# A change to a kernel

A Trainium2 kernel in raw Bass. Each change is traced through the code before it is run; then its result is given, and at the end why.

## The inputs

From the reference program:

~~~python
D_MODEL = 1024
BATCH = 1
SEQ = 256
DEPTH = 1
N_MIXERS = 2
D_RNN = 1280
LRU_BLOCKS = 16
LRU_BLOCK_W = D_RNN // LRU_BLOCKS
CONV_W = 4
LRU_C = 8.0
N_HEADS = 16
N_KV_HEADS = 4
HEAD_DIM = 64
GROUP = N_HEADS // N_KV_HEADS
WINDOW = 128
ATT_BLOCK = WINDOW
Q_DIM = N_HEADS * HEAD_DIM
KV_DIM = N_KV_HEADS * HEAD_DIM
QKV_DIM = Q_DIM + 2 * KV_DIM
N_GROUPS = 4
EXPERTS_PER_GROUP = 8
N_EXPERTS = N_GROUPS * EXPERTS_PER_GROUP
TOP_K = 2
D_EXPERT = 512
MOE_BLOCK = 128
ALPHA = (2 * DEPTH) ** 0.25
BETA = (8 * DEPTH) ** -0.25
LN_EPS = 1e-5
N_REC_LAYERS = (DEPTH + N_MIXERS - 1) // N_MIXERS
N_ATT_LAYERS = DEPTH // N_MIXERS
DEPTH_2 = 2
ALPHA_2 = (2 * DEPTH_2) ** 0.25
BETA_2 = (8 * DEPTH_2) ** -0.25
N_A = (DEPTH_2 + 1) // 2
N_B = DEPTH_2 // 2
D_FF = 2816
ML_HEADS = 4
ML_DQK = D_MODEL // (2 * ML_HEADS)
ML_DV = D_MODEL // ML_HEADS
ML_QK = ML_HEADS * ML_DQK
ML_PROJ = 2 * ML_QK + 2 * D_MODEL + 4 * ML_HEADS
CHUNK = 64
N_Q_HEADS = D_MODEL // HEAD_DIM
BLOCK = 128
def setup_inputs(seed=0):
    out = dict(first_inputs(seed))
    for name, value in second_inputs(seed + 1).items():
        if name != "x":
            out[name + "_2"] = value
    return out
def setup_inputs(seed=0):
    import zlib
    import numpy as np
    out = dict(_drawn_inputs(seed))
    spreads = {}
    factors = {'rec_conv_b': 2.821,
     'rec_b_r': 34.006,
     'rec_b_i': 26.102,
     'moe_b_group': 4.853,
     'moe_b_expert': 4.93,
     'ml_norm_g_2': 26.488,
     'at_sink_2': 31.648}
    for name, (base, spread) in spreads.items():
        noise = np.random.default_rng([zlib.crc32(name.encode()), seed]).standard_normal(out[name].shape)
        drawn = base * np.exp(spread * noise) if base else spread * noise
        out[name] = __import__('jax').numpy.asarray(drawn.astype(out[name].dtype))
    for name, factor in factors.items():
        out[name] = (out[name] * factor).astype(out[name].dtype)
    return out
~~~

## The kernel

This version passes the check below. Parts that the changes do not touch are left out, as marked.

~~~python
from contextlib import ExitStack
import numpy as np
import concourse.bass as bass
from concourse import mybir
F32 = mybir.dt.float32
F32R = mybir.dt.float32r
I32 = mybir.dt.int32
U32 = mybir.dt.uint32
ALU = mybir.AluOpType
ACT = mybir.ActivationFunctionType
AX_X = mybir.AxisListType.X
P = 128
T = 256
TT = T // P
D = 1024
# ... lines 16 to 22 stand in the diff
C = 64
SLOTS = 2 * T
BLOCKS = T // C
BROWS = NE * 2 * C
ALPHA_2 = 4.0 ** 0.25
FF, FSTEP = 2816, 256
NSTEP = FF // FSTEP
MLH, DQK, DV = 4, 128, 256
NH, HD, NKV = 16, 64, 4
WINDOW = 128
NEG = -1e30
UNIT = 2048
RING = 12
N_LN = 8
SPLIT_NORMS = (1, 3, 4, 6)
class Own:
    def __init__(self, eng, sem):
        self.eng, self.sem, self.n = eng, sem, 0
    def did(self, ins):
        ins.then_inc(self.sem, 1)
        self.n += 1
        return self.n
    def then(self, ins):
        self.eng.wait_ge(self.sem, self.did(ins))
def build(nc, A, out, dbg=None, stages=99):
    ctx = ExitStack()
    with ctx:
        def sb(name, shape, dt=F32):
            return ctx.enter_context(nc.sbuf_tensor(name, shape, dt))
        def sem(name):
            return ctx.enter_context(nc.semaphore(name))
        ring = sb("ring", [P, RING, UNIT])
        arena_at = nc.sbuf_base
        arena = sb("arena", [P, 6 * UNIT])
        split = [[nc.alloc_sbuf_tensor_at(f"split_{kind}_{part}", [P, UNIT], F32R,
                                          offset=arena_at + (2 * j + i) * UNIT * 4)
                  for i, part in enumerate(("hi", "lo"))] for j, kind in enumerate("gud")]
        x_tok = sb("x_tok", [P, TT, D])
        xT = sb("xT", [P, KT, T])
        parts_at = nc.sbuf_base
        x_parts = sb("x_parts", [P, 2 * KT * T])
        x_hi, x_lo = [nc.alloc_sbuf_tensor_at(f"x_{part}", [P, KT, T], F32R, offset=parts_at + i * KT * T * 4)
                      for i, part in enumerate(("hi", "lo"))]
        h_hi = sb("h_hi", [P, 2, 2, T], F32R)
        h_lo = sb("h_lo", [P, 2, 2, T], F32R)
        work = sb("work", [P, 4 * T])
        silu = work[:, 0:2 * T].rearrange("p (a t) -> p a t", a=2)
        h_raw = work[:, 2 * T:].rearrange("p (a t) -> p a t", a=2)
        gb_row = sb("gb_row", [P, 2, D])
        ident = sb("ident", [P, P])
        upper = sb("upper", [P, P])
        lower = sb("lower", [P, P])
        strict = sb("strict", [P, P])
# ... lines 76 to 83 stand in the diff
        stats = sb("stats", [P, 2, 2, 6])
        mean_var = sb("mean_var", [P, 2, 2])
        rstd = sb("rstd", [P, 2])
        var_eps = sb("var_eps", [P, 2])
        neg_half = sb("neg_half", [P, 8])
        bank = [ctx.enter_context(nc.psum_tensor(f"bank{i}", [P, HALF], F32)) for i in range(8)]
        landed = [sem(f"landed{i}") for i in range(RING)]
        s_x, s_misc, s_gbrow, s_out = sem("s_x"), sem("s_misc"), sem("s_gbrow"), sem("s_out")
        consts, own_dve, own_pool = sem("consts"), sem("own_dve"), sem("own_pool")
# ... lines 93 to 103 stand in the diff
        recA_used = sem("recA_used")
        if True:
            block = ctx.enter_context(nc.Block())
            g_ln = {}
            for name in ("ln_in", "ln_var", "ln_rstd", "ln_hat", "ln_tr", "ln_evac_act", "ln_evac_dve",
                         "ln_hi", "ln_lo", "ln_tok"):
                g_ln[name] = sem(name)
# ... lines 111 to 123 stand in the diff
            xs = arena[:, 0:KT * 768].rearrange("p (k s) -> p k s", k=KT)
            onehot = arena[:, 6144:7168].rearrange("p (t s) -> p t s", t=TT)
            xe = [arena[:, 7168 + i * 512:7680 + i * 512].rearrange("p (k c) -> p k c", k=KT) for i in range(2)]
            sil_e, h_e = arena[:, 8192:8704], arena[:, 8704:9216]
            hT_e = [arena[:, 9216 + i * 256:9472 + i * 256].rearrange("p (k c) -> p k c", k=4) for i in range(2)]
            y_e = [arena[:, 9728 + i * 512:10240 + i * 512] for i in range(2)]
            rows_b = arena[:, 10752:11776].rearrange("p (v t) -> p v t", v=4)
            rows_diag = arena[:, 8192:9216].rearrange("p (v t j) -> p v t j", v=4, t=TT)
            pick_e = [arena[:, 11776 + i * 256:12032 + i * 256] for i in range(2)]
            route_w = sb("route_w", [P, KT, NG + NE])
            route_b = sb("route_b", [P, NG + NE])
            RT = work
            iota_s = sb("iota_s", [P, SLOTS])
            start_i = sb("start_i", [1, NE + 1], I32)
            s_route, own_sel = sem("s_route"), sem("own_sel")
            sel_tmp = work[:, 0:T]
            def rt(a, *shape):
                n = int(np.prod(shape))
# ... lines 142 to 161 left out
            gates = [rt(688, TT), rt(690, TT)]
            slot_p = rt(692, 1)
            i_8m = rt(724, EPG)
            cmax = rt(732, 1)
            g_e = rt(733, TT, NG)
            v_rank = rt(744, TT, NE)
            v_cnt = rt(808, NE)
            place = rt(840, BLOCKS, NE)
            NXT = [None]
# ... lines 171 to 186 stand in the diff
                        for j in range(6):
                            if wait is not None:
                                wait(j)
                            n = 6 * p + j
                            if j < 4:
                                w = (w1, w3)[j % 2]
                                src = w[bass.ds(e, 1), :, 4 * (j // 2):4 * (j // 2) + 4, :].rearrange("e p k f -> (e p) k f") \
                                    if not isinstance(e, int) else w[e, :, 4 * (j // 2):4 * (j // 2) + 4, :]
                                dst = unit_view(n, 4)
                            else:
                                src = w2[bass.ds(e, 1), :, 2 * (j - 4):2 * (j - 4) + 2, :].rearrange("e p k f -> (e p) k f") \
# ... lines 198 to 206 stand in the diff
                                if j < 4:
                                    sp.wait_ge(mo["ha"] if j < 2 else mo["hb"], 2 * it + p - 1)
                                else:
                                    sp.wait_ge(mo["y"], 2 * it + p - 1)
                            expert_loads(2 * it + p, p, free)
                    sp.wait_ge(mo["start"], 1)
                    over = sp.value_load(start_i[0:1, NE:NE + 1])
                    with sp.If(over > C):
                        overflow_loads(sp)
                later_loads(sp)
                if True:
                    sp.wait_ge(DONE[0], DONE[1])
                    sp.dma_start(out[0].rearrange("(t p) d -> p t d", p=P), x_tok[:]).then_inc(s_out, 16)
                    sp.wait_ge(s_out, 16)
            in2 = [A["ffn_w_in_2"][l, i].rearrange("(k p) n -> p k n", p=P) for l in range(2) for i in range(2)]
            out2 = [A["ffn_w_out_2"][l, i].rearrange("(k p) d -> p k d", p=P) for l in range(2) for i in range(2)]
            ml_in = A["ml_w_in_2"][0].rearrange("(k p) n -> p k n", p=P)
            ml_out = A["ml_w_out_2"][0].rearrange("(k p) d -> p k d", p=P)
            at_in = A["at_w_in_2"][0].rearrange("(k p) n -> p k n", p=P)
            at_out = A["at_w_out_2"][0].rearrange("(k p) d -> p k d", p=P)
            f_lo = [sem(f"ffn_lo_{k}") for k in "gud"]
            f_hi = [sem(f"ffn_hi_{k}") for k in "gud"]
            f_mm = [sem(f"ffn_mm_{k}") for k in "gud"]
            f_silu, f_h, f_hhi, f_hlo = sem("ffn_silu"), sem("ffn_h"), sem("ffn_hhi"), sem("ffn_hlo")
            mx_tr, mx_act, mx_dve, mx_used = sem("mix_turned"), sem("mix_act"), sem("mix_dve"), sem("mix_used")
            ml = {n: sem("ml_" + n) for n in ("gp", "af", "l", "logf", "cum", "diag", "q", "k", "v", "o", "qs", "ks", "vs",
                                              "os", "b", "mask", "s", "nm", "exp", "p", "tr", "pt", "h", "h3", "ve", "rs",
                                              "y", "param", "exp0")}
            at = {n: sem("at_" + n) for n in ("k", "v", "q", "ka", "kd", "vd", "qa", "qd", "s", "nm", "p", "tr", "pt", "o",
                                              "ds", "sum", "oe", "iota")}
            FIRST = UA + UM
            units = []
            at_unit = {}
            def add_ffn(f):
# ... lines 241 to 245 left out
                for kind, s_ in order:
                    at_unit["f", f, kind, s_] = FIRST + len(units)
                    if kind < 2:
                        src, k = in2[f][:, :, kind * FF + s_ * FSTEP:kind * FF + (s_ + 1) * FSTEP], KT
                    else:
                        src, k = out2[f][:, 2 * s_:2 * s_ + 2, :], 2
# ... lines 252 to 278 left out
            def later_loads(sp):
                last = {3: at_unit["f", 0] + 33, 4: at_unit["f", 1], 5: at_unit["f", 2], 6: at_unit["f", 2] + 33,
                        7: at_unit["f", 3], 99: FIRST + len(units)}.get(stages, FIRST)
                for n in range(FIRST, last):
                    k, src, _ = units[n - FIRST]
                    sp.wait_ge(*unit_used(n - RING))
                    sp.dma_start(unit_view(n, k), src).then_inc(landed[n % RING], 16)
            def here(eng, n):
                eng.wait_ge(landed[n % RING], 16 * (n // RING + 1))
            DONE = [G["ln_tok"], 2 * min(stages, N_LN)]
            ov = {n: sem("ov_" + n) for n in ("load", "xe", "h", "silu", "hm", "tr", "hT", "y", "ysb", "sel", "comb")}
# ... lines 290 to 293 left out
            def overflow_loads(sp):
                sp.wait_ge(mo["y"], NE)
                for n, b, e in each_overflow(sp):
                    sp.wait_ge(ov["y"], n + 1)
                    for j in range(6):
                        w = (w1, w3)[j % 2] if j < 4 else w2
                        k0, kn = (4 * (j // 2), 4) if j < 4 else (2 * (j - 4), 2)
                        src = w[bass.ds(e, 1), :, k0:k0 + kn, :].rearrange("e p k f -> (e p) k f")
                        sp.dma_start(unit_view(j, kn), src).then_inc(ov["load"], 16)
            def pool_program(pool):
                own = Own(pool, own_pool)
                for m, v in ((ident, 0.0), (upper, 1.0), (lower, 1.0), (strict, 1.0)):
                    own.then(nc.gpsimd.memset(m[:], v))
                pool_last = own.did(nc.gpsimd.memset(neg_half[:], -0.5))
                nc.gpsimd.memset(ones[:], 1.0).then_inc(consts, 1)
                nc.gpsimd.affine_select(out=ident[:], in_=ident[:], compare_op=ALU.not_equal, fill=1.0, base=0,
# ... lines 310 to 313 left out
                                        pattern=[[-1, P]], channel_multiplier=1).then_inc(consts, 1)
                nc.gpsimd.affine_select(out=strict[:], in_=strict[:], compare_op=ALU.is_gt, fill=0.0, base=0,
                                        pattern=[[1, P]], channel_multiplier=-1).then_inc(consts, 1)
                nc.gpsimd.iota(iota_s[:], pattern=[[1, SLOTS]], base=0, channel_multiplier=0,
                               allow_small_or_imprecise_dtypes=True).then_inc(consts, 1)
                for j in range(2):
                    pool.wait_ge(consts, 6 + j)
                    nc.gpsimd.iota(slot_p[64 * j:64 * j + 64, :], pattern=[[0, 1]], base=0, channel_multiplier=1,
                                   allow_small_or_imprecise_dtypes=True).then_inc(consts, 1)
# ... lines 323 to 333 stand in the diff
                    pool.dma_start(gb_raw[at:at + 8 * rows, :], src.rearrange("s (k p) -> (s k) p", p=P)).then_inc(s_misc, 16)
                pool.dma_start(ng_raw[:], A["ml_norm_g_2"][0].rearrange("(k p) -> k p", p=P)).then_inc(s_misc, 16)
                pool.dma_start(route_w[:, :, 0:NG], A["moe_w_group"][0].rearrange("(k p) n -> p k n", p=P)).then_inc(s_route, 16)
                pool.dma_start(route_w[:, :, NG:], A["moe_w_expert"][0].rearrange("(k p) n -> p k n", p=P)).then_inc(s_route, 16)
                pool.dma_start(route_b[:, 0:NG], A["moe_b_group"][0:1, :].partition_broadcast(P) if False else A["moe_b_group"].broadcast_to((P, NG))).then_inc(s_route, 16)
                pool.dma_start(route_b[:, NG:], A["moe_b_expert"].broadcast_to((P, NE))).then_inc(s_route, 16)
                pool.dma_start(gate_w[:], A["ml_w_in_2"][0].rearrange("(k p) n -> p k n", p=P)[:, :, 3072:3088]).then_inc(ml["param"], 16)
                pool.dma_start(gate_b[:], A["ml_gate_b_2"].broadcast_to((P, 16))).then_inc(ml["param"], 16)
                pool.dma_start(sink[:], A["at_sink_2"].broadcast_to((P, NH))).then_inc(ml["param"], 16)
# ... lines 343 to 352 left out
            def norm_pool(pool, own, L, after=None):
                g_src, b_src, s = (A["ln_g"], A["ln_b"], L) if L < 2 else (A["ln_g_2"], A["ln_b_2"], L - 2)
# ... lines 355 to 358 left out
                for t in range(TT):
                    pool.wait_ge(G["ln_var"], 2 * L + t + 1)
                    nc.gpsimd.tensor_tensor(rstd[:, t:t + 1], var_eps[:, t:t + 1], neg_half[:, 0:1], ALU.pow) \
                        .then_inc(G["ln_rstd"], 1)
                pool.wait_ge(s_gbrow, 32 * (L + 1))
                if L < N_LN - 1:
                    pool.wait_ge(G["ln_tr"], 4 * (L + 1))
                else:
                    pool.wait_ge(G["ln_hat"], 2 * (L + 1))
                if after and after[1]:
                    pool.wait_ge(mo["gath"], KT)
                for t in range(TT):
                    own.then(nc.gpsimd.tensor_tensor(x_tok[:, t, :], x_tok[:, t, :], gb_row[:, 0, :], ALU.mult))
                    nc.gpsimd.tensor_tensor(x_tok[:, t, :], x_tok[:, t, :], gb_row[:, 1, :], ALU.add).then_inc(G["ln_tok"], 1)
                pool.wait_ge(G["ln_tok"], 2 * (L + 1))
            def norm_dve(dve, own, L, alpha, from_psum=True):
                for t in range(TT):
                    if from_psum:
                        dve.wait_ge(G["ln_in"], 2 * L + t + 1)
                        if L > 0 and t == 0:
                            dve.wait_ge(G["ln_tok"], 2 * L)
# ... lines 380 to 385 left out
                    own.then(nc.vector.bn_aggr(mean_var[:, t, :], stats[:, t, :, :].rearrange("p a b -> p (a b)")))
                    nc.vector.tensor_scalar(var_eps[:, t:t + 1], mean_var[:, t, 1:2], EPS, None, ALU.add).then_inc(G["ln_var"], 1)
                for t in range(TT):
                    dve.wait_ge(G["ln_rstd"], 2 * L + t + 1)
                    nc.vector.tensor_scalar(x_tok[:, t, :], x_tok[:, t, :], mean_var[:, t, 0:1], rstd[:, t:t + 1],
                                            ALU.subtract, ALU.mult).then_inc(G["ln_hat"], 1)
                if L < N_LN - 1:
                    norm_evac_dve(dve, L)
            def norm_evac_dve(dve, L):
                for b in (1, 3):
                    dve.wait_ge(G["ln_tr"], 4 * L + b + 1)
                    for k in (2 * b, 2 * b + 1):
                        i = nc.vector.tensor_scalar(xT[:, k, :], bank[4 + b][:, (k % 2) * T:(k % 2) * T + T],
                                                    gbT[:, 8 * L + k:8 * L + k + 1],
                                                    gbT[:, 64 + 8 * L + k:64 + 8 * L + k + 1], ALU.mult, ALU.add)
                    i.then_inc(G["ln_evac_dve"], 1)
                if L in SPLIT_NORMS:
                    n = SPLIT_NORMS.index(L)
                    for b in range(4):
                        dve.wait_ge(G["ln_hi"], 4 * n + b + 1)
                        nc.vector.tensor_tensor(x_lo[:, 2 * b:2 * b + 2, :], xT[:, 2 * b:2 * b + 2, :],
                                                x_hi[:, 2 * b:2 * b + 2, :].bitcast(F32), ALU.subtract).then_inc(G["ln_lo"], 1)
            def norm_evac_act(act, L):
                for b in (0, 2):
                    act.wait_ge(G["ln_tr"], 4 * L + b + 1)
                    for k in (2 * b, 2 * b + 1):
                        i = nc.scalar.activation(xT[:, k, :], bank[4 + b][:, (k % 2) * T:(k % 2) * T + T], ACT.Identity,
                                                 scale=gbT[:, 8 * L + k:8 * L + k + 1],
                                                 bias=gbT[:, 64 + 8 * L + k:64 + 8 * L + k + 1])
                    i.then_inc(G["ln_evac_act"], 1)
                if L in SPLIT_NORMS:
                    for b in range(4):
                        s = G["ln_evac_dve"] if b % 2 else G["ln_evac_act"]
                        act.wait_ge(s, 2 * L + b // 2 + 1)
                        nc.scalar.activation(x_hi[:, 2 * b:2 * b + 2, :], xT[:, 2 * b:2 * b + 2, :], ACT.Copy).then_inc(G["ln_hi"], 1)
            def norm_pe(pe, L):
                for t in range(TT):
                    pe.wait_ge(G["ln_hat"], 2 * L + t + 1)
                    for k in range(KT):
                        i = nc.tensor.transpose(bank[4 + k // 2][:, (k % 2) * T + t * P:(k % 2) * T + t * P + P],
                                                x_tok[:, t, k * P:(k + 1) * P], ident[:])
                        if t == TT - 1 and k % 2:
                            i.then_inc(G["ln_tr"], 1)
# ... lines 429 to 441 stand in the diff
                for k in range(KT):
                    for t in range(TT):
                        i = nc.tensor.transpose(bank[k // 2][:, (k % 2) * T + t * P:(k % 2) * T + t * P + P],
                                                x_tok[:, t, k * P:(k + 1) * P], ident[:])
                    if k % 2:
                        i.then_inc(s_xT0, 1)
# ... lines 448 to 483 stand in the diff
                                i = nc.tensor.matmul(bank[2 * t + hf][:], gelu[:, 2 * g + b, t * P:(t + 1) * P],
                                                     w[:, b, hf * HALF:(hf + 1) * HALF],
                                                     start=(g == 0 and b == 0), stop=(g == GROUPS - 1 and b == 1))
                            if g == GROUPS - 1 and b == 1:
                                i.then_inc(G["ln_in"], 1)
# ... lines 489 to 539 stand in the diff
                            act.wait_ge(r["const"], 3)
                        for gate, th in ((0, th_r), (1, th_i)):
# ... lines 542 to 548 stand in the diff
                        for b in range(2):
                            nb = 2 * q + b
                            i = nc.scalar.activation(th_r[q % 2][:, b, :], th_r[q % 2][:, b, :], ACT.Tanh,
                                                     scale=lam_q[:, 9, nb:nb + 1], bias=lam_q[:, 9, nb:nb + 1])
                        i.then_inc(r["t"], 1)
# ... lines 554 to 575 stand in the diff
                own.then(nc.vector.reciprocal(lam_q[:, 5, :], lam_q[:, 4, :]))
                own.then(nc.vector.tensor_tensor(lam_q[:, 6, :], e, lam_q[:, 5, :], ALU.mult))
                own.then(nc.vector.tensor_tensor(lam_q[:, 7, :], lam_q[:, 6, :], lam_q[:, 6, :], ALU.mult))
                own.then(nc.vector.tensor_scalar(lam_q[:, 8, :], lam_q[:, 7, :], 1.0 / 17, 1.0 / 15, ALU.mult, ALU.add))
                for c in (13, 11, 9, 7, 5, 3, 1):
                    own.then(nc.vector.tensor_tensor(lam_q[:, 8, :], lam_q[:, 8, :], lam_q[:, 7, :], ALU.mult))
                    own.then(nc.vector.tensor_scalar(lam_q[:, 8, :], lam_q[:, 8, :], 1.0 / c, None, ALU.add))
                own.then(nc.vector.tensor_tensor(lam_q[:, 8, :], lam_q[:, 8, :], lam_q[:, 6, :], ALU.mult))
# ... lines 584 to 613 stand in the diff
                        own.then(nc.vector.tensor_scalar(rec_b[s], rec_b[s], 2.0, -1.0, ALU.mult, ALU.add))
                        own.then(nc.vector.tensor_tensor(root[s], root[s], th_i[s], ALU.mult))
                        for b in range(2):
                            i = nc.vector.tensor_tensor_scan(h_b[s][:, b, :], rec_b[s][:, b, :], root[s][:, b, :], 0.0,
                                                             ALU.mult, ALU.add)
                            own.did(i)
                        dve.wait_ge(own_dve, own.n)
                        nc.vector.tensor_tensor(gelu[:, 2 * q:2 * q + 2, :], h_b[s], gelu[:, 2 * q:2 * q + 2, :],
                                                ALU.mult).then_inc(r["y"], 1)
            def moe_pe(pe):
# ... lines 624 to 626 left out
                for t in range(TT):
                    for k in range(KT):
                        i = nc.tensor.matmul(lgp[:, t, :], xT[:, k, t * P:(t + 1) * P], route_w[:, k, :],
# ... lines 630 to 649 left out
                i.then_inc(mo["rows"], 1)
                pe.wait_ge(mo["rows_sb"], 2)
                pe.wait_ge(mo["h0"], 1)
                def hidden(e, p, count):
                    pe.wait_ge(mo["xe"], e + 1)
                    for k in range(KT):
                        for j in range(2):
                            n = 6 * p + 2 * (k // 4) + j
                            if k % 4 == 0:
                                pe.wait_ge(landed[n], count)
# ... lines 660 to 663 left out
                def down(e, p, count):
                    pe.wait_ge(mo["hT"], e + 1)
                    for k in range(4):
                        n = 6 * p + 4 + k // 2
                        if k % 2 == 0:
                            pe.wait_ge(landed[n], count)
# ... lines 670 to 678 left out
                def combine(e, p, first=False, last=False):
                    pe.wait_ge(mo["ysb"], e + 1)
                    pe.wait_ge(mo["sel"], e + 1)
                    for t in range(TT):
# ... lines 683 to 685 left out
                        if last:
                            i.then_inc(G["ln_in"], 1)
# ... lines 688 to 706 left out
                with pe.If(over > C):
                    pe.sem_inc(ov["y"], 1)
                    pe.sem_inc(ov["h"], 1)
                    pe.sem_inc(ov["comb"], 1)
# ... lines 711 to 737 left out
            def moe_dve(dve, own):
                th = own.then
# ... lines 740 to 780 left out
                nc.vector.tensor_tensor(a12, flat(A1[0]), flat(A1[1]), ALU.add).then_inc(mo["assign"], 1)
# ... lines 782 to 810 left out
                for k in range(1, KT, 2):
                    dve.wait_ge(mo["gath"], k + 1)
                    nc.vector.tensor_scalar(xs[:, k, 0:SLOTS], bank[k][:], gbT[:, k:k + 1], gbT[:, 64 + k:65 + k],
                                            ALU.mult, ALU.add).then_inc(mo["gath_ev"], 1)
# ... lines 815 to 825 left out
                dve.wait_ge(mo["rows"], 1)
# ... lines 827 to 837 left out
                def select_sum(p, s):
                    nc.vector.tensor_tensor(pick_e[p], pick_e[p], sel_tmp, ALU.add).then_inc(s, 1)
# ... lines 840 to 872 left out
            def moe_act(act):
# ... lines 874 to 881 left out
                def gate(e, p):
# ... lines 883 to 933 left out
            def split_act(act, f, kind, s_):
# ... lines 935 to 938 left out
                nc.scalar.activation(split[kind][0][:], unit(n), ACT.Copy).then_inc(f_hi[kind], 1)
# ... lines 940 to 983 left out
            def ffn_pe(pe, f, L):
                n_split = SPLIT_NORMS.index(L)
                def up(kind, s_, c):
                    pe.wait_ge(f_lo[kind], c + 1)
                    for m in range(2):
                        for k in range(KT):
                            if s_ == 0 and kind == 0 and m == 0 and k % 2 == 0:
                                pe.wait_ge(G["ln_lo"], 4 * n_split + k // 2 + 1)
# ... lines 992 to 996 left out
                def down(s_, c, first=False, last=False):
                    pe.wait_ge(f_hlo, c + 1)
                    pe.wait_ge(f_lo[2], c + 1)
                    for k in range(2):
                        for t in range(TT):
# ... lines 1002 to 1006 left out
                            if last and k == 1:
                                i.then_inc(G["ln_in"], 1)
# ... lines 1009 to 1023 left out
                pe.sem_inc(f_mm[2], 1)
# ... lines 1025 to 1064 left out
            def ml_pe(pe):
# ... lines 1066 to 1082 left out
                def rows(u0, banks, s, free):
# ... lines 1084 to 1142 left out
            def branch_out(pe, rows, name, u0, m):
# ... lines 1144 to 1150 left out
                for u in range(4):
# ... lines 1152 to 1154 left out
                    for k in range(2):
                        for t in range(TT):
# ... lines 1157 to 1160 left out
                            if u == 3 and k == 1:
                                i.then_inc(G["ln_in"], 1)
# ... lines 1163 to 1196 left out
            def ml_dve(dve, own):
                th = own.then
# ... lines 1199 to 1264 left out
                def head_norm(h):
# ... lines 1266 to 1272 left out
                    nc.vector.tensor_scalar(ve4, mv4[:, :, 1], EPS, None, ALU.add).then_inc(ml["ve"], 1)
# ... lines 1274 to 1417 left out
            def at_dve(dve, own):
                th = own.then
# ... lines 1420 to 1443 left out
                for h in range(NH):
# ... lines 1445 to 1458 left out
                    if h % 4 == 3:
                        h4 = slice(h - 3, h + 1)
                        dve.wait_ge(at["nm"], h + 1)
                        nc.vector.tensor_tensor(a_ds[:, :, h4], a_nm[:, :, h4], sink[:, h4].unsqueeze(1).broadcast_to((P, TT, 4)),
                                                ALU.add).then_inc(at["ds"], 1)
# ... lines 1464 to 1586 left out
~~~

## The check

Each version is built for the chip and then run in the instruction-level simulator with its race detector on. The run must end, and the outputs must be finite and agree with the reference within bounds. A version can fail by a data race, a semaphore race, a deadlock, NaN or inf, wrong values, a read of memory that it has not written, or a refusal by the build. The simulator fills memory that was never written with NaN and refuses most reads of bytes that still belong to an earlier tile. The race detector takes semaphore waits and drains, with what follows from them, as order. Queue order serves between TensorE's matmuls and transposes, except in the row-tile case below; on another engine it does not order a compute instruction's write after an earlier compute instruction's read, whatever the distance. It also counts as data races, when nothing orders them, two engines on one PSUM bank and 32-partition quadrant, reads included; two matmuls from different row tiles of one tiling mode into one bank and quadrant; and two Pool instructions in which different Q7 cores both read or both write the same 16 partitions, the cores being counted from each operand's start partition. A wait on an engine's compute instruction covers its earlier compute instructions. Most reads of SBUF or PSUM bytes last written under another tensor's name are refused, padding included.

## Change 1, to the kernel above

~~~diff
--- before.py
+++ after.py
@@ -16,7 +16,24 @@
 KT = D // P
 HALF = 512
 D_RNN, NB, BW, CONV = 1280, 16, 80, 4
-GROUPS = NB // 2
+CH = D_RNN // P
+GROUPS = CH // 2
+PERIOD = int(np.lcm(BW, P)) // P
+def gate_tiles():
+    tiles, col = [], 0
+    for c in range(PERIOD):
+        lo, hi, row = c * P, c * P + P, [(c, 0, P)]
+        if lo % BW:
+            row.append((c - 1, 0, -(-(BW - lo % BW) // 32) * 32))
+        if hi % BW:
+            first = (P - hi % BW) // 32 * 32
+            row.append((c + 1, first, P - first))
+        tiles.append([])
+        for a, first, rows in row:
+            tiles[c].append((a, first, rows, col))
+            col += rows
+    return tiles, col
+GATE_TILES, GATE_COLS = gate_tiles()
 ALPHA = 2.0 ** 0.25
 EPS = 1e-5
 NG, EPG, NE, FE = 4, 8, 32, 512
@@ -76,8 +93,8 @@
         ones = sb("ones", [P, P])
         gb_raw = sb("gb_raw", [P, P])
         gbT = sb("gbT", [P, P])
-        misc_raw = sb("misc_raw", [P, BW])
-        misc = sb("misc", [BW, P])
+        misc_raw = sb("misc_raw", [8 * CH, P])
+        misc = sb("misc", [P, 8 * CH])
         ng_raw = sb("ng_raw", [KT, P])
         ngT = sb("ngT", [P, KT])
         small = sb("small", [P, 64])
@@ -93,11 +110,12 @@
         arena_v = lambda a, n: arena[:, a:a + n]
         unit = lambda n: ring[:, n % RING, :]
         rec_w_in = A["rec_w_in"][0].rearrange("(k p) n -> p k n", p=P)
-        rec_w_out = A["rec_w_out"][0].rearrange("(n p) d -> p n d", p=BW)
+        rec_w_out = A["rec_w_out"][0].rearrange("(n p) d -> p n d", p=P)
         w1 = A["moe_w1"][0].rearrange("e (k p) f -> e p k f", p=P)
         w3 = A["moe_w3"][0].rearrange("e (k p) f -> e p k f", p=P)
         w2 = A["moe_w2"][0].rearrange("e (k p) d -> e p k d", p=P)
-        UA = 3 * GROUPS
+        UR = 3 * GROUPS
+        UA = 2 * RING
         UM = 6 * NE
         def unit_view(n, k):
             return unit(n).rearrange("p (k n) -> p k n", k=k)
@@ -111,13 +129,13 @@
             G = g_ln
             r = {n: sem("rec_" + n) for n in ("gelu", "x_sb", "conv", "ri_mm", "tanh", "sqrt",
                                               "t", "y", "const", "q")}
-            gelu = arena[0:BW, 8192:8192 + NB * T].rearrange("p (n t) -> p n t", n=NB)
-            buf = lambda a: [arena[0:BW, a + g * 512:a + g * 512 + 512].rearrange("p (b t) -> p b t", b=2)
+            buf = lambda a: [arena[:, a + g * 512:a + g * 512 + 512].rearrange("p (b t) -> p b t", b=2)
                              for g in range(2)]
-            xp = [arena[0:BW, g * 518:g * 518 + 518].rearrange("p (b t) -> p b t", b=2) for g in range(2)]
-            xc, th_r, th_i, root, rec_b = buf(1040), buf(2064), buf(3088), buf(4112), buf(5136)
-            h_b = buf(6160)
-            lam_q = sb("lam_q", [BW, 12, NB])
+            xp = [arena[:, g * 518:g * 518 + 518].rearrange("p (b t) -> p b t", b=2) for g in range(2)]
+            xc = arena[:, 1040:1040 + CH * T].rearrange("p (n t) -> p n t", n=CH)
+            th_r, th_i, root, rec_b, h_b = buf(3600), buf(4624), buf(5648), buf(6672), buf(7696)
+            gelu = arena[:, 8720:8720 + CH * T].rearrange("p (n t) -> p n t", n=CH)
+            lam_q = sb("lam_q", [P, 12, CH])
             mo = {n: sem("moe_" + n) for n in (
                 "logit", "e1", "e2", "exp1", "exp2", "assign", "rank", "pos", "gath", "gath_ev", "start", "xe",
                 "ha", "hb", "silu", "h", "tr", "hT", "y", "ysb", "h0", "diag", "rows", "rows_sb", "sel", "comb")}
@@ -171,16 +189,14 @@
             rel = {}
             def sync_program(sp):
                 sp.dma_start(x_tok[:], A["x"][0].rearrange("(t p) d -> p t d", p=P)).then_inc(s_x, 16)
-                for n in range(UA):
+                for n in range(UR):
                     if n >= RING:
                         sp.wait_ge(recA_used, n - RING + 1)
                     if n < 2 * GROUPS:
-                        src = rec_w_in[:, :, n * 2 * BW:(n + 1) * 2 * BW]
-                        dst = unit(n)[:, 0:KT * 2 * BW].rearrange("p (k n) -> p k n", k=KT)
+                        src, dst = rec_w_in[:, :, n * 2 * P:(n + 1) * 2 * P], unit_view(n, KT)
                     else:
                         g = n - 2 * GROUPS
-                        src = rec_w_out[:, 2 * g:2 * g + 2, :]
-                        dst = unit_view(n, 2)[0:BW]
+                        src, dst = rec_w_out[:, 2 * g:2 * g + 2, :], unit_view(n, 2)
                     sp.dma_start(dst, src).then_inc(landed[n % RING], 16)
                 if stages >= 2:
                     def expert_loads(e, p, wait):
@@ -198,9 +214,16 @@
                                     if not isinstance(e, int) else w2[e, :, 2 * (j - 4):2 * (j - 4) + 2, :]
                                 dst = unit_view(n, 2)
                             sp.dma_start(dst, src).then_inc(landed[n], 16)
+                    def first_free(slot):
+                        if slot >= UR - RING:
+                            sp.wait_ge(recA_used, slot + 1)
+                            sp.sem_inc(landed[slot], 16)
+                        elif slot < UR - RING - 1:
+                            sp.wait_ge(recA_used, RING + slot + 1)
+                        else:
+                            sp.wait_ge(G["ln_in"], TT)
                     for p in range(2):
-                        expert_loads(p, p, lambda j, p=p: sp.wait_ge(recA_used, UA - RING + 6 * p + j + 1) if 6 * p + j + 1 < RING
-                                     else sp.wait_ge(G["ln_in"], TT))
+                        expert_loads(p, p, lambda j, p=p: first_free(6 * p + j))
                     with sp.Fori(1, NE // 2) as it:
                         for p in range(2):
                             def free(j, p=p):
@@ -323,11 +346,10 @@
                 pool.wait_ge(consts, 8)
                 nc.gpsimd.iota(i_8m, pattern=[[1, EPG]], base=-64, channel_multiplier=0,
                                allow_small_or_imprecise_dtypes=True).then_inc(consts, 1)
-                pool.dma_start(misc_raw[0:64, :], A["rec_conv_w"][0].rearrange("k (n p) -> (k n) p", p=BW)).then_inc(s_misc, 16)
+                pool.dma_start(misc_raw[0:CONV * CH, :], A["rec_conv_w"][0].rearrange("k (n p) -> (k n) p", p=P)).then_inc(s_misc, 16)
                 for j, name in enumerate(("rec_conv_b", "rec_b_r", "rec_b_i", "rec_lambda")):
-                    pool.dma_start(misc_raw[64 + 16 * j:80 + 16 * j, :], A[name][0].rearrange("(n p) -> n p", p=BW)).then_inc(s_misc, 16)
-                pool.dma_start(wri[:, 0], A["rec_w_r"][0].rearrange("n k j -> k n j")).then_inc(s_wri, 16)
-                pool.dma_start(wri[:, 1], A["rec_w_i"][0].rearrange("n k j -> k n j")).then_inc(s_wri, 16)
+                    at = (CONV + j) * CH
+                    pool.dma_start(misc_raw[at:at + CH, :], A[name][0].rearrange("(n p) -> n p", p=P)).then_inc(s_misc, 16)
                 for j, (name, rows) in enumerate((("ln_g", 2), ("ln_g_2", 6), ("ln_b", 2), ("ln_b_2", 6))):
                     at = (0, 16, 64, 80)[j]
                     src = A[name][0] if rows == 2 else A[name].rearrange("l s d -> (l s) d")
@@ -429,13 +451,26 @@
             def xT_ready(pe, L):
                 pe.wait_ge(G["ln_evac_act"], 2 * (L + 1))
                 pe.wait_ge(G["ln_evac_dve"], 2 * (L + 1))
-            wri = x_parts[0:BW, 0:2 * NB * BW].rearrange("p (g n j) -> p g n j", g=2, n=NB)
-            s_wri = sem("s_wri")
+            wri = x_parts[:, 0:4 * GATE_COLS].rearrange("p (g q j) -> p g q j", g=2, q=2)
+            s_wri, s_wzero = sem("s_wri"), sem("s_wzero")
             s_par, s_parT, s_xT0, s_xT0b = sem("s_par"), sem("s_parT"), sem("s_xT0"), sem("s_xT0b")
             GCH = ((0, 512), (512, 768))
-            def keep_warm(pe, b, n):
-                for i in range(n):
-                    nc.tensor.matmul(bank[b][:, 0:T], ident[:], xT[:, 0, :], start=True, stop=True)
+            pieces = []
+            for n in range(PERIOD * P // BW):
+                lo, hi = n * BW, (n + 1) * BW
+                for c in range(lo // P, (hi - 1) // P + 1):
+                    for a, first, rows, col in GATE_TILES[c]:
+                        k0, k1 = max(lo, a * P), min(hi, (a + 1) * P)
+                        j0, j1 = max(lo, c * P), min(hi, (c + 1) * P)
+                        if k0 < k1:
+                            pieces.append((n, a * P, k0, k1, j0, j1, col + j0 - c * P - first))
+            GATE_PIECES = 2 * len(pieces)
+            def columns(n, o):
+                for b in range(2):
+                    for k in range(KT):
+                        i = nc.tensor.matmul(o[:, b * T:(b + 1) * T], unit_view(n, KT)[:, k, b * P:(b + 1) * P],
+                                             xT[:, k, :], start=(k == 0), stop=(k == KT - 1))
+                i.then_inc(recA_used, 1)
             def rec_pe(pe):
                 pe.wait_ge(s_x, 16)
                 pe.wait_ge(consts, 9)
@@ -448,36 +483,35 @@
                 pe.wait_ge(s_xT0b, 4)
                 for g in range(GROUPS):
                     pe.wait_ge(landed[g % RING], 16)
-                    if g == 4:
+                    if g == 3:
                         pe.wait_ge(s_misc, 16 * 10)
-                        nc.tensor.transpose(bank[4][0:BW, 0:P], misc_raw[:], ident[:])
+                        nc.tensor.transpose(bank[4][:, 0:8 * CH], misc_raw[:], ident[0:8 * CH, 0:8 * CH])
                         nc.tensor.transpose(bank[5][:, 0:P], gb_raw[:], ident[:])
                         nc.tensor.transpose(bank[6][:, 0:KT], ng_raw[:], ident[0:KT, 0:KT]).then_inc(s_par, 1)
                     if g >= 2:
                         pe.wait_ge(r["gelu"], g - 1)
-                    w = unit(g)[:, 0:KT * 2 * BW].rearrange("p (k n) -> p k n", k=KT)
-                    for b in range(2):
-                        for k in range(KT):
-                            i = nc.tensor.matmul(bank[g % 2][0:BW, b * T:(b + 1) * T], w[:, k, b * BW:(b + 1) * BW],
-                                                 xT[:, k, :], start=(k == 0), stop=(k == KT - 1))
-                    i.then_inc(recA_used, 1)
+                    columns(g, bank[g % 2])
                 def gates_of(q):
                     if q == 0:
-                        pe.wait_ge(s_wri, 32)
+                        pe.wait_ge(s_wri, 16 * GATE_PIECES)
                         pe.wait_ge(s_parT, 2)
-                    pe.wait_ge(r["conv"], q + 1)
+                    pe.wait_ge(r["conv"], min(q + 2, GROUPS))
                     if q >= 2:
                         pe.wait_ge(r["tanh"], 2 * (q - 1))
                     for gate in range(2):
                         for b in range(2):
-                            i = nc.tensor.matmul(bank[4 + 2 * gate + q % 2][0:BW, b * T:(b + 1) * T],
-                                                 wri[:, gate, 2 * q + b, :], xc[q % 2][:, b, :], start=True, stop=True)
+                            per, c = divmod(2 * q + b, PERIOD)
+                            tiles = GATE_TILES[c]
+                            for j, (a, first, rows, col) in enumerate(tiles):
+                                i = nc.tensor.matmul(bank[4 + 2 * gate + q % 2][first:first + rows, b * T:(b + 1) * T],
+                                                     wri[:, gate, per, col:col + rows], xc[:, per * PERIOD + a, :],
+                                                     start=(j == 0), stop=(j == len(tiles) - 1), skip_group_check=True)
                         i.then_inc(r["ri_mm"], 1)
                 def project(g):
                     n = 2 * GROUPS + g
                     pe.wait_ge(landed[n % RING], 16 * (n // RING + 1))
                     pe.wait_ge(r["y"], g + 1)
-                    w = unit_view(n, 2)[0:BW]
+                    w = unit_view(n, 2)
                     for b in range(2):
                         for t in range(TT):
                             for hf in range(2):
@@ -489,51 +523,48 @@
                     if g < GROUPS - 1:
                         i.then_inc(recA_used, 1)
                 for g in range(GROUPS):
-                    if g < GROUPS:
-                        n = GROUPS + g
-                        pe.wait_ge(landed[n % RING], 16 * (n // RING + 1))
-                        if g >= 2:
-                            pe.wait_ge(r["x_sb"], g - 1)
-                        else:
-                            pe.wait_ge(r["gelu"], GROUPS - 1 + g)
-                        w = unit(n)[:, 0:KT * 2 * BW].rearrange("p (k n) -> p k n", k=KT)
-                        for b in range(2):
-                            for k in range(KT):
-                                i = nc.tensor.matmul(bank[g % 2][0:BW, b * T:(b + 1) * T], w[:, k, b * BW:(b + 1) * BW],
-                                                     xT[:, k, :], start=(k == 0), stop=(k == KT - 1))
-                        i.then_inc(recA_used, 1)
-                    if 1 <= g < GROUPS:
-                        gates_of(g - 1)
+                    n = GROUPS + g
+                    pe.wait_ge(landed[n % RING], 16 * (n // RING + 1))
+                    if g >= 2:
+                        pe.wait_ge(r["x_sb"], g - 1)
+                    else:
+                        pe.wait_ge(r["gelu"], GROUPS - 1 + g)
+                    columns(n, bank[g % 2])
+                    if g >= 2:
+                        gates_of(g - 2)
+                gates_of(GROUPS - 2)
                 pe.wait_ge(r["x_sb"], GROUPS)
-                keep_warm(pe, 7, 12)
-                for g in range(GROUPS // 2):
-                    project(g)
+                project(0)
                 gates_of(GROUPS - 1)
-                pe.wait_ge(r["tanh"], 2 * GROUPS - 1)
-                keep_warm(pe, 4, 12)
-                for g in range(GROUPS // 2, GROUPS):
+                for g in range(1, GROUPS):
                     project(g)
             def rec_act(act):
+                act.wait_ge(s_wzero, 1)
+                for gate, name in enumerate(("rec_w_r", "rec_w_i")):
+                    blocks = A[name][0].rearrange("(q n) k j -> n k q j", q=2)
+                    for n, row, k0, k1, j0, j1, col in pieces:
+                        act.dma_start(wri[k0 - row:k1 - row, gate, :, col:col + j1 - j0],
+                                      blocks[n, k0 - n * BW:k1 - n * BW, :, j0 - n * BW:j1 - n * BW]).then_inc(s_wri, 16)
                 for b in (0, 2):
                     act.wait_ge(s_xT0, b + 1)
                     nc.scalar.activation(xT[:, 2 * b:2 * b + 2, :], bank[b][:].rearrange("p (a t) -> p a t", a=2), ACT.Copy).then_inc(s_xT0b, 1)
                 for g in range(GROUPS):
                     act.wait_ge(recA_used, g + 1)
-                    nc.scalar.activation(gelu[:, 2 * g:2 * g + 2, :], bank[g % 2][0:BW, :].rearrange("p (b t) -> p b t", b=2),
+                    nc.scalar.activation(gelu[:, 2 * g:2 * g + 2, :], bank[g % 2][:].rearrange("p (b t) -> p b t", b=2),
                                          ACT.Gelu_apprx_tanh).then_inc(r["gelu"], 1)
                 act.wait_ge(r["const"], 1)
                 nc.scalar.activation(lam_q[:, 1, :], lam_q[:, 0, :], ACT.Exp, scale=-1.0).then_inc(r["q"], 1)
-                for g in range(GROUPS + 1):
+                for g in range(GROUPS + 2):
                     if g < GROUPS:
                         act.wait_ge(recA_used, GROUPS + g + 1)
                         if g >= 2:
                             act.wait_ge(r["conv"], g - 1)
                         if g == 0:
                             act.wait_ge(r["const"], 2)
-                        nc.scalar.activation(xp[g % 2][:, :, CONV - 1:], bank[g % 2][0:BW, :].rearrange("p (b t) -> p b t", b=2),
+                        nc.scalar.activation(xp[g % 2][:, :, CONV - 1:], bank[g % 2][:].rearrange("p (b t) -> p b t", b=2),
                                              ACT.Copy).then_inc(r["x_sb"], 1)
-                    if g >= 1:
-                        q = g - 1
+                    if g >= 2:
+                        q = g - 2
                         if q >= 2:
                             act.wait_ge(r["y"], q - 1)
                         if q == 0:
@@ -542,7 +573,7 @@
                             act.wait_ge(r["ri_mm"], 2 * q + gate + 1)
                             for b in range(2):
                                 nb = 2 * q + b
-                                i = nc.scalar.activation(th[q % 2][:, b, :], bank[4 + 2 * gate + q % 2][0:BW, b * T:(b + 1) * T],
+                                i = nc.scalar.activation(th[q % 2][:, b, :], bank[4 + 2 * gate + q % 2][:, b * T:(b + 1) * T],
                                                          ACT.Tanh, scale=0.5, bias=lam_q[:, 10 + gate, nb:nb + 1])
                             i.then_inc(r["tanh"], 1)
                         act.wait_ge(r["tanh"], 2 * q + 1)
@@ -554,22 +585,23 @@
                         act.wait_ge(r["t"], q + 1)
                         nc.scalar.activation(root[q % 2], th_r[q % 2], ACT.Sqrt).then_inc(r["sqrt"], 1)
             def rec_dve(dve, own):
+                nc.vector.memset(x_parts[:], 0.0).then_inc(s_wzero, 1)
                 for b in (1, 3):
                     dve.wait_ge(s_xT0, b + 1)
                     nc.vector.tensor_copy(xT[:, 2 * b:2 * b + 2, :], bank[b][:].rearrange("p (a t) -> p a t", a=2)).then_inc(s_xT0b, 1)
                 dve.wait_ge(s_par, 1)
-                own.then(nc.vector.tensor_copy(misc[:], bank[4][0:BW, 0:P]))
+                own.then(nc.vector.tensor_copy(misc[:], bank[4][:, 0:8 * CH]))
                 nc.vector.tensor_copy(gbT[:], bank[5][:, 0:P]).then_inc(s_parT, 1)
                 nc.vector.tensor_copy(ngT[:], bank[6][:, 0:KT]).then_inc(s_parT, 1)
-                lam = misc[:, 112:128]
+                lam = misc[:, 7 * CH:8 * CH]
                 own.then(nc.vector.tensor_scalar(lam_q[:, 2, :], lam, -1.0, 0.0, ALU.mult, ALU.max))
                 own.then(nc.vector.tensor_scalar(lam_q[:, 3, :], lam, 0.0, None, ALU.max))
                 nc.vector.tensor_tensor(lam_q[:, 0, :], lam_q[:, 2, :], lam_q[:, 3, :], ALU.add).then_inc(r["const"], 1)
                 for g in range(2):
                     i = nc.vector.memset(xp[g][:, :, 0:CONV - 1], 0.0)
                 i.then_inc(r["const"], 1)
-                own.then(nc.vector.tensor_scalar(lam_q[:, 10, :], misc[:, 80:96], 0.5, None, ALU.mult))
-                own.then(nc.vector.tensor_scalar(lam_q[:, 11, :], misc[:, 96:112], 0.5, None, ALU.mult))
+                own.then(nc.vector.tensor_scalar(lam_q[:, 10, :], misc[:, 5 * CH:6 * CH], 0.5, None, ALU.mult))
+                own.then(nc.vector.tensor_scalar(lam_q[:, 11, :], misc[:, 6 * CH:7 * CH], 0.5, None, ALU.mult))
                 dve.wait_ge(r["q"], 1)
                 e = lam_q[:, 1, :]
                 own.then(nc.vector.tensor_scalar(lam_q[:, 4, :], e, 2.0, None, ALU.add))
@@ -584,30 +616,28 @@
                 own.then(nc.vector.scalar_tensor_tensor(out=lam_q[:, 9, :], in0=lam_q[:, 8, :], scalar=2.0, in1=lam_q[:, 2, :],
                                                         op0=ALU.mult, op1=ALU.add))
                 nc.vector.tensor_scalar(lam_q[:, 9, :], lam_q[:, 9, :], 2.0, None, ALU.mult).then_inc(r["const"], 1)
-                for g in range(GROUPS + 1):
+                for g in range(GROUPS + 2):
                     if g < GROUPS:
                         dve.wait_ge(r["x_sb"], g + 1)
-                        if g >= 2:
-                            dve.wait_ge(r["ri_mm"], 2 * (g - 1))
                         for tap in range(CONV):
                             for b in range(2):
                                 nb = 2 * g + b
-                                o, src = xc[g % 2][:, b, :], xp[g % 2][:, b, tap:tap + T]
-                                w = misc[:, tap * NB + nb:tap * NB + nb + 1]
+                                o, src = xc[:, nb, :], xp[g % 2][:, b, tap:tap + T]
+                                w = misc[:, tap * CH + nb:tap * CH + nb + 1]
                                 if tap == 0:
-                                    i = nc.vector.tensor_scalar(o, src, w, misc[:, 64 + nb:65 + nb], ALU.mult, ALU.add)
+                                    i = nc.vector.tensor_scalar(o, src, w, misc[:, CONV * CH + nb:CONV * CH + nb + 1], ALU.mult, ALU.add)
                                 else:
                                     i = nc.vector.scalar_tensor_tensor(out=o, in0=src, scalar=w, in1=o, op0=ALU.mult, op1=ALU.add)
                             if tap < CONV - 1:
                                 own.then(i)
                         i.then_inc(r["conv"], 1)
-                    if g >= 1:
-                        q = g - 1
+                    if g >= 2:
+                        q = g - 2
                         s = q % 2
                         dve.wait_ge(r["t"], q + 1)
                         own.then(nc.vector.tensor_scalar(rec_b[s], th_r[s], 1.0, None, ALU.add))
                         own.then(nc.vector.reciprocal(rec_b[s], rec_b[s]))
-                        v1 = own.did(nc.vector.scalar_tensor_tensor(out=th_i[s], in0=th_i[s], scalar=1.0, in1=xc[s],
+                        v1 = own.did(nc.vector.scalar_tensor_tensor(out=th_i[s], in0=th_i[s], scalar=1.0, in1=xc[:, 2 * q:2 * q + 2, :],
                                                                     op0=ALU.add, op1=ALU.mult))
                         dve.wait_ge(r["sqrt"], q + 1)
                         own.then(nc.vector.tensor_tensor(root[s], root[s], rec_b[s], ALU.mult))
~~~

### Trace

1. The diff, hunk by hunk.
   - Constants: `CH`=10, `GROUPS`=5 (was 8), `PERIOD`=5, `GATE_TILES`, `GATE_COLS`.
   - `misc_raw` becomes [80,128] and `misc` [128,80].
   - `rec_w_out` is split by 128; `UR`=15 and `UA`=24.
   - Arena views: `xp`, `xc`, `th_r` to `h_b`, `gelu` on 128 partitions; `lam_q` [128,12,10].
   - Sync: 15 ring loads, and `first_free` with `sem_inc` on `landed`.
   - Pool: small parameter loads; the `wri` loads leave this queue.
   - `wri` fills `x_parts`; new `s_wzero`, `pieces`, `columns`; `keep_warm` goes.
   - PE: bank 0/1 column loops, gates on banks 4 to 7, `project`.
   - Act: 40 DMAs, `gelu`, a two-step lag. DVE: a memset of `x_parts`, conv into `xc`, the same lag.

2. Gate tiles. c=0: (0,0,128),(1,64,64). c=1: (1,0,128),(0,0,32),(2,96,32). c=2: full plus (1,0,64),(3,64,64). c=3: full plus (2,0,32),(4,96,32). c=4: full plus (3,0,64). Columns: 192+192+256+192+192=1024. `wri` takes 4*1024=4096 elements, exactly `x_parts` (2*8*256). It fits.

3. Pieces. Blocks 0, 2, 5, 7 lie in one tile (1 piece each); blocks 1, 3, 4, 6 straddle two (4 each): 20 pieces, `GATE_PIECES`=40, wait 640. Act issues 2*20 DMAs at 16 each, so 640 means all landed. Block 1, c=0, a=1: columns 128+80-64=144 to 192, inside that tile's 128 to 192. Block 3, c=1, a=2: offset 16 to 32 of 32. Shapes are [k,2,w] on both sides. Unfilled entries are zeroed by the memset, and `act.wait_ge(s_wzero, 1)` orders the DMAs after it.

4. Arena. `xp` ends at 1036; `xc` 1040 to 3600; `th_r` to 4624, `th_i` to 5648, `root` to 6672, `rec_b` to 7696, `h_b` to 8720; `gelu` to 11280, of 12288. No overlap.

5. Ring. Units 0 to 9 hold 8*256=2048 elements from 2560 input columns; units 10 to 14 hold 2*1024. `recA_used` counts 5+5+4=14. Do the expert loads free slots correctly? Slot 0 waits 13 (unit 12), slot 1 waits 14 (unit 13), slot 2 waits `ln_in` (unit 14), slot s>=3 waits s+1. Slots 0 to 2 reach 32 by a second load, slots 3 to 11 by `sp.sem_inc(landed[slot], 16)`. That increment follows `recA_used`, hence PE's wait at 16, so no earlier wait can be met by it. `UA`=24 keeps later indices. Closed.

6. Parameters. Conv rows are 0 to 40, then 10 each to 80. `s_misc` collects 1+4+4+1=10 DMAs, matching `16 * 10`. The transpose output is bank 4 [128,80] with an 80 by 80 identity. PE reaches `g == 3` without needing anything from the waiting DVE beyond the memset of `x_parts` and the `xT` copies. Closed.

7. First column loop on PE: `columns(g, bank[g % 2])` for g=0 to 4, with `pe.wait_ge(r["gelu"], g - 1)` for g>=2. Banks are 0,1,0,1,0. Trip g=2 waits gelu 1, so bank 0's first reader is done. Trip g=4 waits gelu 3, so the g=2 reader of bank 0 is done. Each trip raises `recA_used`, to 5 at the end. Act's trip g waits `recA_used` g+1 and reads `bank[g % 2]`; its trip 4 therefore reads bank 0 and raises gelu to 5.

8. Second column loop, g=0: n=5, target `bank[g % 2]` = bank 0. Which reader must be finished? The last Act reader of bank 0 is gelu trip 4, which is done at gelu>=5. The wait is `pe.wait_ge(r["gelu"], GROUPS - 1 + g)`, which is gelu>=4. That covers trips 0 to 3 only, so bank 1's last reader, not bank 0's. With the former 8 groups, the count 7 covered trip 6, the last even trip; with 5 groups the last even trip is the final one.

9. Does another line order it? Between `columns(4, ...)` and `columns(5, ...)` PE waits only on `landed[5]`, raised by the SP load of unit 5, and on gelu 4. Unit 5 is one of the first 12 loads and waits on nothing from Act. `recA_used` 5 is raised by PE itself, so Act's trip 4 can start only when PE is already free to go on. Nothing from Act's trip 4 returns to PE before the first matmul of unit 5. The Act read of bank 0 and the PE write of bank 0, on all 128 partitions, are unordered. The Trainium skill's PSUM page says a TensorE write and a ScalarE read of one bank and quadrant at once is a collision and must be guarded by semaphore.

10. Trip g=1 waits gelu 5, so bank 1 is safe there; by then unit 5 has already overwritten bank 0. Trips g>=2 wait `x_sb` g-1: trip 2 has x_sb 1, the reader of bank 0 at g=0; trip 4 has x_sb 3. Those close.

11. Gates. `gates_of(q)` reads chunks up to 2q+2, held by conv group q+1; the wait is `min(q + 2, GROUPS)`. At q=4, chunk 9 is c=4 and needs chunks 9 and 8. Bank reuse 4+q%2 waits tanh 2(q-1), covering q-2. The first tile of each half covers 128 rows with `start`, and narrower ones accumulate at 0, 64 or 96, legal column starts.

12. Deadlock. `project(0)` needs y 1, made at DVE trip g=2; `gates_of(3)` needs conv 5 and tanh 4, which come without it. `gates_of(4)` needs tanh 6, from Act trip 4, whose own wait is y 1. No cycle appears. `xc` now has ten separate chunks, so the dropped `ri_mm` wait guards nothing.

13. Weighing: the addressing, counts and deadlock checks close. The odd number of groups leaves gelu trip 4's read of bank 0 unordered with the first matmul of unit 5, on every schedule as regards the semaphores. The forecast is that the race detector reports it before any value comparison.

Verdict before the run: it fails with a data race (chance of passing: 3 in 100).

### Result

The version failed with a data race.

~~~text
PsumBankConflict: PSUM bank conflict (core 0): Activation READ(bank0) and the earlier PE WRITE(bank0) both use PSUM bank 0, partitions 0-31, and nothing orders them: the earlier instruction is PE instruction #100 and engine Activation is only synchronized with PE instructions through #99.
Prior Instruction I-173 :  PE Matmult wait:S[rec_gelu]>=4 out=[dt.float32@bank0_set:[[512, 128], [1, 256]]] in=[dt.float32@xT_set:[[2048, 128], [1, 256]], dt.float32@ring_set+10240:[[24576, 128], [1, 128]]] start_tensor_calc=True stop_tensor_calc=False tile_size=(128, 128) tile_position=(0, 0) 
Current Instruction I-4252 : ACT Activation wait:S[recA_used]>=5 out=[dt.float32@arena_set+10768:[[12288, 128], [1, 512]]] in=[dt.float32@bank0_set:[[512, 128], [1, 512]], 0, 1, 0] func=ActivationFunctionType.Gelu_apprx_tanh  update:S[rec_gelu]++1
~~~

## Trying a fix

Step 8 found it. The later PE Matmult, #100, is unit 5's first (`ring_set+10240` is 5 * 2048) and waits only `rec_gelu` >= 4. The Activation is trip 4 (`arena_set+10768` is 8720 + 8 * 256), still reading bank 0. PE must wait for 5 there.

~~~diff
--- before.py
+++ after.py
@@ -529,5 +529,5 @@
                         pe.wait_ge(r["x_sb"], g - 1)
                     else:
-                        pe.wait_ge(r["gelu"], GROUPS - 1 + g)
+                        pe.wait_ge(r["gelu"], GROUPS)
                     columns(n, bank[g % 2])
                     if g >= 2:
~~~

Waiting for `rec_gelu` 5 places every first-loop read of banks 0 and 1 before unit 5. Trip 4 on Act needs only `recA_used` 5, which PE raises beforehand, so no cycle arises. Trip 1 already waited for 5, and later trips use `x_sb`. No count or space total changes. The remaining risk is a fault that the early stop hid, in the small weight DMAs, the narrow gate tiles or the ring counts; their recount closes. Chance of passing: 87 in 100.

The patched version passed the check.

The check now accepts the kernel, with the fifth gelu trip counted before unit 5; the patched version was not run on a chip. The patch cures the fault. It gives up only the overlap of unit 5's matmuls with that trip's read, which in bank 0 was the fault itself. The cause says "The later PE Matmult"; the message says "the earlier PE WRITE(bank0)", and the matmul is later only in the intended order.

## Why change 1 failed

The deciding rule is in the check's text and in the Trainium skill's PSUM page, which guards by bank and quadrant. Before the change the same wait was enough: with 8 groups the last even gelu trip was 6, within the count of 7. On a chip the results could be wrong. If the two overlap in time, that page reports `PSUM_COLLISION` and wrong reads, and unit 5 could also overwrite group 4 before it is read (not run).

The trace in hindsight. Steps 7 to 9 decided it and hold. Recounted and right: 1024 gate columns, 20 pieces and the wait of 640, arena end 11280, `recA_used` 14, `s_misc` 10 DMAs. The patched version keeps the ring releases, the gate tiles and the two-step lag, so the doubts closed in steps 2 to 6, 11 and 12 are settled for the check. No step rested on left-out lines for the finding; step 5's "`UA`=24 keeps later indices" rests partly on left-out lines, and the passing run bears it out for the check.

To carry over. When a change alters the trip count of a loop that alternates two PSUM banks, recount, where the next loop restarts the alternation, which trip last read each bank and whether the wait's count reaches it; an even count can hide a wait that an odd one exposes.
